# A change to a kernel

A Trainium2 kernel in raw Bass. Each change is traced through the code before it is run; then its result is given, and at the end why.

## The inputs

From the reference program:

~~~python
D_MODEL = 1024
BATCH = 1
SEQ = 256
DEPTH = 2
DEC_BATCH = 1
DEC_SEQ = 256
PAST_LEN = 128
N_EVEN = (DEPTH + 1) // 2
N_ODD = DEPTH // 2
EPS = 1e-6
SSD_HEADS = 16
SSD_HEAD_DIM = 64
SSD_INNER = SSD_HEADS * SSD_HEAD_DIM
SSD_GROUPS = 2
SSD_HPG = SSD_HEADS // SSD_GROUPS
SSD_STATE = 128
SSD_CONV = 3
SSD_CHUNK = 128
SSD_CONV_DIM = SSD_INNER + 2 * SSD_GROUPS * SSD_STATE
MLA_HEADS = 8
MLA_Q_LORA = 256
MLA_KV_LORA = 128
MLA_NOPE = 128
MLA_ROPE = 64
MLA_V = 128
MLA_QBLOCK = 128
ROPE_THETA = 10000.0
EVEN_IN = SSD_INNER + SSD_CONV_DIM + 2 * SSD_HEADS + MLA_Q_LORA + MLA_KV_LORA + MLA_ROPE
EVEN_MIX = SSD_INNER + MLA_HEADS * MLA_V
GLA_HEADS = 4
GLA_KEY = D_MODEL // 2
GLA_VAL = D_MODEL
GLA_HK = GLA_KEY // GLA_HEADS
GLA_HV = GLA_VAL // GLA_HEADS
GLA_GATE_RANK = 16
GLA_GATE_NORM = 16.0
GLA_CHUNK = 64
ODD_IN = 2 * GLA_KEY + 2 * GLA_VAL + 2 * GLA_GATE_RANK
D_FF = 2816
FFN_CONV = 3
kernel_name = 'hybrid_ssd_mla_gla_encoder'
~~~

The reference program's inputs, by name, type and shape:

~~~text
x_prompt: float32 [1, 256, 1024]
x_sample: float32 [1, 256, 1024]
hyb_w_in: float32 [1, 1024, 3040]
ssd_conv_w: float32 [1, 3, 1536]
ssd_conv_b: float32 [1, 1536]
ssd_a_log: float32 [1, 2, 16]
ssd_dt_bias: float32 [1, 2, 16]
ssd_d: float32 [1, 16]
ssd_norm_w: float32 [1, 1024]
mla_q_norm_w: float32 [1, 256]
mla_w_qb: float32 [1, 256, 1536]
mla_kv_norm_w: float32 [1, 128]
mla_w_kvb: float32 [1, 128, 2048]
hyb_w_out: float32 [1, 2048, 1024]
gla_w_in: float32 [1, 1024, 3104]
gla_w_gk2: float32 [1, 2, 16, 512]
gla_b_gk: float32 [1, 2, 512]
gla_norm_w: float32 [1, 256]
gla_w_out: float32 [1, 1024, 1024]
ffn_w_in: float32 [2, 1024, 5632]
ffn_conv_w: float32 [2, 3, 5632]
ffn_conv_b: float32 [2, 5632]
ffn_w_out: float32 [2, 2816, 1024]
norm_w: float32 [2, 4, 1024]
~~~

## The kernel

This version passes the check below. Parts that the changes do not touch are left out, as marked.

~~~python
from contextlib import ExitStack
import concourse.bass as bass
import numpy as np
from concourse import mybir
F32, F32R = mybir.dt.float32, mybir.dt.float32r
ACT, ALU, AX = mybir.ActivationFunctionType, mybir.AluOpType, mybir.AxisListType
P = 128
D = 1024
KD = D // P
SEQ, NREQ = 256, 2
T = SEQ * NREQ
NBLK = T // P
# ... lines 13 to 36 left out
    slot, after, loads, split_at = [], [], [], {}
# ... lines 38 to 57 left out
PAIRS = KD // 2
# ... lines 59 to 70 left out
def build_program(nc, x_in, w_stream, w_gk, params, consts, rope, glac, out):
    ctx = ExitStack()
    with ctx:
        sems = {}
        def sem(name):
            if name not in sems:
                sems[name] = ctx.enter_context(nc.semaphore(name))
            return sems[name]
        def sb(name, cols, dtype=F32, stack=ctx, parts=P):
            return stack.enter_context(nc.sbuf_tensor(name, [parts, cols], dtype))
        xres = sb("xres", KD * T)
# ... lines 82 to 89 left out
        rstd = sb("rstd", T)
# ... lines 91 to 103 left out
        small = sb("small", 16)
# ... lines 105 to 107 left out
        with ExitStack() as s:
            m_ffn = sb("m_ffn", KD * T, F32, s)
# ... lines 110 to 203 left out
        bank = [ctx.enter_context(nc.psum_tensor(f"bank{i}", [P, T], F32)) for i in range(8)]
        def ck(t, c, n=1):
            return t[:, bass.ds(c * T, n * T)]
        def ckr(t, c, r, n=1):
            return t[:].rearrange("p (c r s) -> p c r s", r=NREQ, s=SEQ)[:, c:c + n, r]
# ... lines 209 to 214 left out
        def req(ap):
            return ap.rearrange("p (r s) -> p r s", r=NREQ)
        PER_FFN = {"fin_u": 2 * FF, "fin_mid": 2 * FF, "fin_taps": 4 * FF, "fin_gelu": FF, "fin_prod": FF, "fin_hi": FF,
                   "fin_lo": FF}
        PER_OUT = {"out_m": lambda k: EARLY[k] + 2 * len(LATE[k]), "out_sq": lambda k: EARLY[k],
                   "out_acc": lambda k: EARLY[k] - 1, "out_late": lambda k: len(LATE[k]),
                   "out_lsq": lambda k: 2 * len(LATE[k])}
        PER_HALF = {name: NREQ for name in ("out_ss", "out_sd", "out_rs", "out_sp")}
        PER_HALF |= {"res_t": NREQ * PAIRS, "res_x": NREQ * PAIRS}
        PER_NORM = {"res_hi": NREQ * KD, "res_lo": NREQ * KD, "res_sq": NREQ * PAIRS, "res_red": NREQ, "res_ss": 1,
                    "res_sd": 1, "res_rs": 1, "res_sp": 1, "res_rstd": 1}
        def of(name, k):
            if name in PER_OUT:
                return sum(PER_OUT[name](q) for q in range(k))
            if name in PER_NORM:
                return PER_NORM[name] * (k + 1)
            return {**PER_FFN, **PER_HALF}[name] * k
# ... lines 232 to 236 left out
        def load(sp, f):
            name, u, k0, kts = BLOCKS[f]
            if f in (WIDE[0][0], WIDE[0][0] + 1):
                sp.wait_ge(sem("mla_o"), MHEADS)
            elif f in (WIDE[1][0], WIDE[1][0] + 1):
                sp.wait_ge(sem("gla_s"), 2 * GLA_HEADS)
            elif f >= SLOTS:
                sp.wait_ge(mm, AFTER[f] + 1)
            sp.dma_start(raw[SLOT[f]][:, 0:kts * P], w_stream[name][u][:, k0 * P:(k0 + kts) * P]).then_inc(
                raw_in[SLOT[f]], 16)
        def hi(act, f):
            s, n = SLOT[f], BLOCKS[f][3] * P
            act.wait_ge(raw_in[s], LOADS[f] * 16)
            nc.scalar.activation(whi[s][:, 0:n], raw[s][:, 0:n], ACT.Copy).then_inc(w_hi, 1)
# ... lines 251 to 267 left out
        def product(pe, f, out_ap, a_hi, a_lo, kts=None, k0=0, w0=0, start=True, stop=True, by_chunk=None, r=None,
# ... lines 269 to 272 left out
            for k in range(kts):
# ... lines 274 to 277 left out
                else:
                    ah, al = ckr(a_hi, k0 + k, r)[:, 0], ckr(a_lo, k0 + k, r)[:, 0]
# ... lines 280 to 295 left out
        def rstd_of(r):
            return of_request(bank[6 + r], r)
        def spread_tokens(out_ap, by_token, c0, n):
            for b in range(n):
                last = nc.tensor.matmul(out_ap[:, b * P:(b + 1) * P],
                                        by_token[:, c0 + b:c0 + b + 1].to_broadcast([P, P]), ident[:],
                                        start=True, stop=True)
            return last
        def pe_out(pe, k, a_of_block, first_by_chunk=None, first_beside=None, banks_free=None):
            name, per = OUT[k]
            base = BASE[name]
            for c in range(GROUPED.get(k, 0), EARLY[k]):
                if k in GROUPED:
                    pe.wait_ge(sem("out_m"), of("out_m", k) + c - GROUPED[k] + 1)
                elif c >= 2:
                    pe.wait_ge(sem("out_m"), of("out_m", k) + c - 1)
# ... lines 312 to 321 left out
            for r in range(NREQ):
                done = 0
                for c in LATE[k]:
                    if len(LATE[k]) > 1:
                        pe.wait_ge(sem("out_m"), of("out_m", k) + c - 1 + 2 * r)
                    else:
                        pe.wait_ge(sem("out_m"), of("out_m", k) + c - 1 + r)
# ... lines 329 to 347 left out
        def pe_out_spread(pe, k, r):
            pe.wait_ge(sem("out_rs"), of("out_rs", k) + r + 1)
            spread_tokens(rstd_of(r), small, 8 + 2 * r, 2).then_inc(sem("out_sp"), 1)
        def pe_group(pe, k, name, banks):
            base = BASE[name]
            for r in range(NREQ):
                for c in range(KD):
                    pe.wait_ge(sem("res_lo"), of("res_lo", k) + r * KD + c + 1)
                    for j in range(GROUP[k]):
                        if r == 0 and c == 0:
                            pe.wait_ge(w_lo, base + j + 1)
                        first, last = three(base + j, of_request(banks[j], r), ckr(xw_hi, c, r)[:, 0],
                                            ckr(xw_lo, c, r)[:, 0], c, c == 0, c == KD - 1)
# ... lines 361 to 372 left out
        def pe_res_spread(pe, k):
            pe.wait_ge(sem("ident_in"), 16)
            pe.wait_ge(sem("res_rs"), of("res_rs", k) + 1)
            spread_tokens(bank[6], small, 12, NBLK).then_inc(sem("res_sp"), 1)
        def act_out(act, k, m_tile, between=None):
            name, per = OUT[k]
            base = BASE[name]
            for c in range(EARLY[k]):
# ... lines 381 to 388 left out
                nc.scalar.activation(ck(m_tile, c), obank(k, c)[:], ACT.Copy,
                                     scale=prm("norm", m_norm(k) + c)).then_inc(sem("out_m"), 1)
            his(act, base + EARLY[k] * per)
            nc.scalar.activation(small[:, k + 1:k + 2], prm("eps"), ACT.Sqrt)
            def late(r):
                for i, c in enumerate(LATE[k]):
                    if r == 0:
                        act.wait_ge(sem("out_late"), of("out_late", k) + i + 1)
                    else:
                        act.wait_ge(mm, base + (c + 1) * per)
                    nc.scalar.activation(of_request(cbuf[2 + i], r), late_bank(k, c, r),
                                         ACT.Square).then_inc(sem("out_lsq"), 1)
                    nc.scalar.activation(ckr(m_tile, c, r)[:, 0], late_bank(k, c, r), ACT.Copy,
                                         scale=prm("norm", m_norm(k) + c)).then_inc(sem("out_m"), 1)
            def deviation(r):
                act.wait_ge(sem("out_ss"), of("out_ss", k) + r + 1)
                nc.scalar.activation(small[:, 8 + 2 * r:10 + 2 * r], bank[7][:, 2 * r:2 * r + 2], ACT.Sqrt,
                                     bias=prm("eps"), scale=1.0 / D).then_inc(sem("out_sd"), 1)
            late(0)
            deviation(0)
            if k < 3:
                act_res_high(act, k, 0, 0, 2 * TURN[k] - 2)
            late(1)
            if k < 3:
                act_res_high(act, k, 0, 2 * TURN[k] - 2, 2 * TURN[k])
            deviation(1)
            if between:
                between()
            if k < 3:
                act_res_high(act, k, 0, 2 * TURN[k], KD)
        def act_res_high(act, k, r, c0, c1):
            for c in range(c0, c1):
                act.wait_ge(sem("res_x"), of("res_x", k) + r * PAIRS + c // 2 + 1)
                nc.scalar.activation(ckr(xw_hi, c, r)[:, 0], ckr(xres, c, r)[:, 0], ACT.Copy,
                                     scale=prm("norm", x_norm(k) + c)).then_inc(sem("res_hi"), 1)
        def act_res_squares(act, k, r, sqx):
            for i in range(PAIRS):
                nc.scalar.activation(ckr(sqx, 2 * i, r, 2), ckr(xres, 2 * i, r, 2),
                                     ACT.Square).then_inc(sem("res_sq"), 1)
        def act_res_rstd(act, k, at):
            act.wait_ge(sem("res_ss"), of("res_ss", k) + 1)
            nc.scalar.activation(small[:, 12:16], bank[7][:, 4:8], ACT.Sqrt, bias=prm("eps"),
                                 scale=1.0 / D).then_inc(sem("res_sd"), 1)
            his(act, at)
            if k in (0, 2):
                his(act, at + 1)
            act.wait_ge(sem("res_sp"), of("res_sp", k) + 1)
            nc.scalar.activation(rstd[:], bank[6][:], ACT.Copy).then_inc(sem("res_rstd"), 1)
        def act_res(act, k, sqx):
            name, per = OUT[k]
            end = BASE[name] + KD * per
            act_res_squares(act, k, 0, sqx)
            act_res_high(act, k, 1, 0, KD)
            late = range(BASE[name] + EARLY[k] * per + 1, end + 1)
            his(act, late[0])
            act_res_squares(act, k, 1, sqx)
            for at in late[1:]:
                his(act, at)
            act_res_rstd(act, k, end + 1)
        def pool_add_square(pool, k, c):
            pool.wait_ge(sem("out_sq"), of("out_sq", k) + c + 1)
            if c > 1:
                pool.wait_ge(sem("out_acc"), of("out_acc", k) + c - 1)
            nc.gpsimd.tensor_tensor(sqacc[:], sqacc[:], cbuf[c % 2][:], ALU.add).then_inc(sem("out_acc"), 1)
        def pool_out(pool, k):
            name, per = OUT[k]
            base = BASE[name]
            for c in range(EARLY[k]):
                if c >= GROUPED.get(k, 0):
                    for at in range(base + (1 if k in GROUPED and c == GROUPED[k] else c * per), base + (c + 1) * per):
                        los(pool, at)
                if c:
                    pool_add_square(pool, k, c)
            for at in range(base + EARLY[k] * per, base + KD * per + 1):
                los(pool, at)
        def dve_res(dve, k, m_tile):
            def reciprocals(r):
                cols = slice(8 + 2 * r, 10 + 2 * r)
                dve.wait_ge(sem("out_sd"), of("out_sd", k) + r + 1)
                nc.vector.reciprocal(small[:, cols], small[:, cols]).then_inc(sem("out_rs"), 1)
            def scale(r, i):
                if i == 0:
                    dve.wait_ge(sem("out_sp"), of("out_sp", k) + r + 1)
                if i == PAIRS - 1:
                    dve.wait_ge(sem("out_m"), of("out_m", k) + EARLY[k] + len(LATE[k]) * (r + 1))
# ... lines 474 to 485 stand in the diff
                        scale(r, i + 1)
                    add(r, i)
                    if i < PAIRS - 1 and k < 3:
                        scale(r, i + 1)
                    if k < 3:
                        for c in (2 * i, 2 * i + 1):
                            dve_res_low(dve, k, r, c)
                    if r == 0 and i == TURN[k] - 1:
                        reciprocals(1)
        def dve_res_low(dve, k, r, c):
            dve.wait_ge(sem("res_hi"), of("res_hi", k) + r * KD + c + 1)
            nc.vector.scalar_tensor_tensor(out=ckr(xw_lo, c, r)[:, 0], in0=ckr(xres, c, r)[:, 0],
                                           scalar=prm("norm", x_norm(k) + c), in1=ckr(xw_hi, c, r)[:, 0].bitcast(F32),
                                           op0=ALU.mult, op1=ALU.subtract).then_inc(sem("res_lo"), 1)
        def dve_res_rstd(dve, k, sqx):
            for r in range(NREQ):
                dve.wait_ge(sem("res_sq"), of("res_sq", k) + (r + 1) * PAIRS)
                nc.vector.tensor_reduce(of_request(sqacc, r),
                                        sqx[:].rearrange("p (c r s) -> p r s c", c=KD, r=NREQ)[:, r], AX.X,
                                        ALU.add).then_inc(sem("res_red"), 1)
            dve.wait_ge(sem("res_sd"), of("res_sd", k) + 1)
            nc.vector.reciprocal(small[:, 12:16], small[:, 12:16]).then_inc(sem("res_rs"), 1)
            dve.wait_ge(sem("res_rstd"), of("res_rstd", k) + 1)
        def act_start(act):
            hi(act, 0)
            act.wait_ge(sem("par_in"), 16)
            for r in range(NREQ):
                for c in range(KD):
                    if c % 2 == 0:
                        act.wait_ge(sem(f"x_in{r * PAIRS + c // 2}"), 16)
                    nc.scalar.activation(ckr(xw_hi, c, r)[:, 0], ckr(xres, c, r)[:, 0], ACT.Copy,
                                         scale=prm("norm", x_norm(-1) + c)).then_inc(sem("res_hi"), 1)
            hi(act, 1)
            hi(act, 2)
            for r in range(NREQ):
                act_res_squares(act, -1, r, zbuf)
        def pool_start(pool):
            pool.wait_ge(w_lo, 2)
            lo(pool, nc.gpsimd, 2)
        def dve_start(dve):
            lo(dve, nc.vector, 0)
            for r in range(NREQ):
                for c in range(KD):
                    dve_res_low(dve, -1, r, c)
            lo(dve, nc.vector, 1)
        def pe_start(pe, banks):
            pe.wait_ge(sem("ones_set"), 1)
            for r in range(NREQ):
                product(pe, 0, of_request(banks[0], r), xw_hi, xw_lo, r=r, wait=r == 0, last_of_block=r == 1,
                        by_chunk=("res_lo", r * KD))
            for j in (1, 2):
                product(pe, j, banks[j][:], xw_hi, xw_lo)
        def dve_taps(dve, src, dst, w, n, of, center, taps, count):
            dve.wait_ge(sem(center), count + 1)
            nc.vector.scalar_tensor_tensor(out=req(dst[:])[:, :, 1:SEQ], in0=req(src[:])[:, :, 0:SEQ - 1],
                                           scalar=prm(w, of), in1=req(dst[:])[:, :, 1:SEQ], op0=ALU.mult,
                                           op1=ALU.add).then_inc(sem(taps), 1)
            dve.wait_ge(sem(taps), 2 * count + 1)
            nc.vector.scalar_tensor_tensor(out=req(dst[:])[:, :, 0:SEQ - 1], in0=req(src[:])[:, :, 1:SEQ],
                                           scalar=prm(w, of + 2 * n), in1=req(dst[:])[:, :, 0:SEQ - 1], op0=ALU.mult,
                                           op1=ALU.add).then_inc(sem(taps), 1)
        def scaled(dve, out_ap, src):
            return nc.vector.tensor_tensor(out_ap, src[:], rstd[:], ALU.mult)
        def fbank(j):
            return bank[(2 + j) % 6]
        def pe_fin(pe, l):
            base, k = BASE[f"fin{l}"], 2 * l
            g = GROUP[k]
            pe_group(pe, k, f"fin{l}", [fbank(j) for j in range(g)])
            for j in range(g, 2 * FF):
                if j >= 6:
                    pe.wait_ge(sem("fin_u"), of("fin_u", l) + j - 5)
                product(pe, base + j, fbank(j)[:], xw_hi, xw_lo,
                        beside={2: lambda: pe_res_sums(pe, k), 7: lambda: pe_res_spread(pe, k)} if j == g else None)
        def act_fin(act, l):
            base = BASE[f"fin{l}"]
            for t in range(FF):
                for u in range(2):
                    act.wait_ge(sem("fin_u"), of("fin_u", l) + 2 * t + u + 1)
                    if t:
# ... lines 566 to 577 left out
                nc.scalar.activation(ck(g_hi, t), cbuf[3][:], ACT.Copy).then_inc(sem("fin_hi"), 1)
        def dve_fin(dve, l):
# ... lines 580 to 584 left out
            for t in range(FF):
# ... lines 586 to 600 left out
                nc.vector.tensor_tensor(cbuf[3][:], cbuf[2][:], cbuf[1][:], ALU.mult).then_inc(
# ... lines 602 to 642 left out
        def act_hin(act):
# ... lines 644 to 684 left out
            for j in range(2 * Z0, 24):
                gate(j)
                i = j - TURN0
                if 0 <= i < NBLK:
                    act.wait_ge(sem("xs_T"), 2 * i + 1)
                    nc.scalar.activation(xtok[0][:, i * T:(i + 1) * T], bank[4][:],
                                         ACT.Copy).then_inc(sem("xtok_act"), 1)
# ... lines 692 to 746 left out
        group_rstd = [rstd, sqacc]
# ... lines 748 to 750 left out
        def act_dt(act):
# ... lines 752 to 756 left out
            nc.scalar.activation(small[0:64, 0:1], prm("alog")[0:64], ACT.Exp).then_inc(sem("dt_act"), 1)
# ... lines 758 to 768 left out
        def sp_reach(sp, c):
            if c == 0:
                sp.wait_ge(sem("dt_act"), 9)
                sp.dma_start(gt_rows, gt[:]).then_inc(sem("gt_out"), 16)
                sp.wait_ge(sem("gt_out"), 16)
            if c >= 2:
                sp.wait_ge(sem("ssd_far"), c - 1)
            for u in range(2):
                for d in range(2):
                    row, at = 32 * d + 2 * c + u, P * (1 - d)
                    to = req(reach[c % 2][u * HDIM:(u + 1) * HDIM, :])[:, :, at:at + P]
                    sp.dma_start(to, req(gt_rows[row:row + 1, :])[:, :, at:at + P].broadcast_to([HDIM, NREQ, P])).then_inc(
# ... lines 781 to 787 left out
        def dve_dt_first(dve):
            dve.wait_ge(sem("hin_u"), 1)
            nc.vector.tensor_scalar(dt_f, mq[0:64, 0:T], prm("dtb")[0:64], DT_LEAST, ALU.add, ALU.max).then_inc(
                sem("dt_dve"), 1)
        def dve_dt(dve, meanwhile):
# ... lines 793 to 798 left out
            step(nc.vector.tensor_tensor(dt_f, dt_f, cbuf[3][0:64, :], ALU.add))
            done(2)
            step(nc.vector.tensor_scalar(dta_f, dt_f, small[0:64, 0:1], -1.0, ALU.mult, ALU.mult))
            done(3)
            for r in range(NREQ):
                f = slice(r * SEQ, (r + 1) * SEQ)
                step(nc.vector.tensor_tensor_scan(out=sum_f[0:32, f], data0=ones[0:32, 0:SEQ], data1=dta_f[0:32, f],
                                                  initial=0.0, op0=ALU.mult, op1=ALU.add))
                step(nc.vector.tensor_tensor_scan(out=sum_f[32:64, f][:, ::-1], data0=ones[32:64, 0:SEQ],
                                                  data1=dta_f[32:64, f][:, ::-1],
                                                  initial=0.0, op0=ALU.mult, op1=ALU.add))
            meanwhile(0)
            done(7)
            for d in range(2):
                rows, at = slice(32 * d, 32 * d + 32), P - 1 + d
                total = req(sum_f[rows, :])
                step(nc.vector.tensor_tensor(req(a_f[rows, :]), total,
                                             total[:, :, at:at + 1].broadcast_to([32, NREQ, SEQ]), ALU.subtract))
# ... lines 817 to 826 left out
        def act_picks(act):
            act.wait_ge(sem("ident_in"), 16)
            act.wait_ge(sem("cst_in"), 16)
            for h in (slice(0, 64), slice(64, 128)):
                nc.scalar.activation(ident_r[h, :], ident[h, h], ACT.Copy).then_inc(sem("picks"), 1)
            nc.scalar.activation(eye_r[:], ident[:], ACT.Copy).then_inc(sem("picks"), 1)
            nc.scalar.activation(never_r[:], con("never", 2 * P), ACT.Copy).then_inc(sem("picks"), 1)
# ... lines 834 to 863 left out
        def dve_x_turn(dve, i):
# ... lines 865 to 870 left out
            nc.vector.tensor_tensor(by_head(wx[0], i), by_head(bank[4], 0), far_weight(i, 0), ALU.mult).then_inc(
# ... lines 872 to 876 left out
        def far_weight(i, half):
            at = i * P + 32 * (i % 2) + GHEADS * half
            return cols[:, at:at + GHEADS].unsqueeze(2).broadcast_to([P, GHEADS, HDIM])
        def pool_mask(pool, n):
# ... lines 881 to 883 left out
            nc.gpsimd.tensor_tensor(e.rearrange("p r (s x) -> p r s x", s=2), e.rearrange("p r (s x) -> p r s x", s=2),
                                    own[:, :, 0::3], ALU.mult).then_inc(sem("ssd_m"), 1)
        def pool_far(pool, i):
# ... lines 887 to 889 left out
            nc.gpsimd.tensor_tensor(by_head(wx[1], i), by_head(xtok[1], i), far_weight(i, 1), ALU.mult).then_inc(
# ... lines 891 to 893 left out
        def pool_ssd(pool):
            def add_square(c):
                pool.wait_ge(sem("ssd_sq"), c + 1)
                if c % 4:
# ... lines 898 to 900 left out
                    nc.gpsimd.tensor_tensor(acc[:], acc[:], sqbuf[c % 2][:], ALU.add).then_inc(sem("ssd_acc"), 1)
# ... lines 902 to 912 left out
        def dve_both_ways(dve, n):
            dve.wait_ge(sem("ssd_exp"), EXPS * (n + 1))
            nc.vector.tensor_tensor(ebuf[n % 4][:], ebuf[n % 4][:], abank(n, 1)[:], ALU.add).then_inc(
                sem("ssd_both"), 1)
        def dve_ssd(dve):
            def far_part(c):
                dve.wait_ge(sem("far_mm"), c + 1)
                dve.wait_ge(sem(f"reach_in{c % 2}"), 64 * (c // 2 + 1))
                nc.vector.tensor_tensor(bank[6][:], bank[6][:], reach[c % 2][:], ALU.mult).then_inc(sem("ssd_far"), 1)
            def skip(c):
                dve.wait_ge(sem("ssd_far"), c + 1)
                nc.vector.scalar_tensor_tensor(out=ck(xbc, c), in0=ck(xbc, c), scalar=prm("dskip", c),
                                               in1=bank[6][:], op0=ALU.mult, op1=ALU.add).then_inc(
                                                   sem("ssd_skip"), 1)
            def near_part(c):
                dve.wait_ge(sem("y_mm"), 2 * c + 2)
                dve.wait_ge(sem("ssd_skip"), c + 1)
                nc.vector.tensor_tensor(ck(xbc, c), ck(xbc, c), bank[4 + c % 2][:], ALU.add).then_inc(sem("ssd_y"), 1)
            def gated(c):
                dve.wait_ge(sem("ssd_y"), 2 * c + 1)
                nc.vector.tensor_tensor(ck(zbuf, c), ck(zbuf, c), ck(xbc, c), ALU.mult).then_inc(sem("ssd_y"), 1)
# ... lines 934 to 992 left out
        def dve_ssd_norm(dve, c):
            dve.wait_ge(sem("ssd_rs"), NBLK * (c // 4 + 1))
            nc.vector.tensor_tensor(ck(zbuf, c), ck(zbuf, c), group_rstd[c // 4][:], ALU.mult).then_inc(
                sem("ssd_n"), 1)
        def act_ssd_high(act, c):
            act.wait_ge(sem("ssd_n"), c + 1)
            nc.scalar.activation(ck(xw_hi, c), ck(zbuf, c), ACT.Copy, scale=prm("ssdn", c)).then_inc(
                sem("ssd_hi"), 1)
        def dve_ssd_low(dve, c):
            dve.wait_ge(sem("ssd_hi"), c + 1)
            nc.vector.scalar_tensor_tensor(out=ck(xw_lo, c), in0=ck(zbuf, c), scalar=prm("ssdn", c),
                                           in1=ck(xw_hi, c).bitcast(F32), op0=ALU.mult,
                                           op1=ALU.subtract).then_inc(sem("ssd_lo"), 1)
        def pe_spread(pe, n, first=False):
# ... lines 1007 to 1013 left out
            for d in range(2):
                pick = ident_r[:, 32 * d + n:32 * d + n + 1].to_broadcast([P, P])
                nc.tensor.matmul(abank(v, d)[:].rearrange("p (b x) -> p b x", b=NBLK), never_r[:, d * P:(d + 1) * P],
                                 eye_r[:].unsqueeze(1).broadcast_to([P, NBLK, P]), start=True, stop=False)
# ... lines 1018 to 1079 left out
        def dve_mla_scale(dve):
            for i in range(3):
                dve.wait_ge(sem("mla_rs"), min(i, 1) + 1)
                nc.vector.tensor_tensor(ck(mq, 1 + i), ck(mq, 1 + i), cbuf[2 + min(i, 1)][:],
                                        ALU.mult).then_inc(sem("mla_n"), 1)
        def act_mla_prep(act):
            act.wait_ge(sem("mla_n"), 3)
            act.wait_ge(sem("ssd_y"), 8)
            for i in range(2):
                nc.scalar.activation(ck(qn_hi, i), ck(mq, 2 + i), ACT.Copy, scale=prm("qn", i)).then_inc(
                    sem("mla_hi"), 1)
            act.wait_ge(sem("ssd_y"), 12)
            nc.scalar.activation(ckv_hi[:], ck(mq, 1), ACT.Copy, scale=prm("kvn")).then_inc(sem("mla_hi"), 1)
        def dve_mla_low(dve):
            for i, (dst, src, w) in enumerate(((ck(qn_lo, 0), ck(qn_hi, 0), prm("qn", 0)),
# ... lines 1095 to 1097 left out
                nc.vector.scalar_tensor_tensor(out=dst, in0=ck(mq, 1 + (i + 1) % 3), scalar=w, in1=src.bitcast(F32),
                                               op0=ALU.mult, op1=ALU.subtract).then_inc(sem("mla_lo"), 1)
# ... lines 1100 to 1103 left out
        def dve_mla_rotated(dve):
            dve.wait_ge(sem("rope_in"), 16)
            dve.wait_ge(sem("mla_kr"), 1)
            for i in range(2):
                nc.vector.tensor_tensor(kr_part[i][:], bank[2 + i][:], cosin[:, i * T:(i + 1) * T],
                                        ALU.mult).then_inc(sem("mla_kd"), 1)
        def dve_mla_prep(dve):
            dve.wait_ge(sem("mla_kd"), 2)
            dve.wait_ge(sem("ssd_y"), 16)
            for u in range(2):
                on = slice(64 * u, 64 * u + 64)
                nc.vector.tensor_tensor(kre[u][on, :], kr_part[0][on, :], kr_part[1][on, :],
                                        ALU.add).then_inc(sem("mla_kd"), 1)
# ... lines 1117 to 1256 left out
        def act_mla(act):
            base = BASE["mla"]
            def copy(i, e):
# ... lines 1260 to 1269 left out
                nc.scalar.activation(out_ap, bank[(0, 1, 0, v_bank(i, 1), 1, 0)[e]][:], ACT.Copy).then_inc(
# ... lines 1271 to 1281 left out
            def turned(n):
# ... lines 1283 to 1285 left out
                nc.scalar.activation(probT[:, 0:T], bank[4][:], ACT.Copy).then_inc(sem("mla_pT_act"), 1)
            def outs(n):
                act.wait_ge(sem("mla_o"), n + 1)
                nc.scalar.activation(ck(co_hi, n), bank[6 + n % 2][:], ACT.Copy).then_inc(sem("mla_ohi"), 1)
# ... lines 1290 to 1323 left out
        def dve_mla(dve):
# ... lines 1325 to 1327 left out
            def rope_cos(i):
# ... lines 1329 to 1331 left out
                nc.vector.tensor_tensor(qr[:], ubuf[0][:], cosin[:, 0:T], ALU.mult).then_inc(sem("mla_qr"), 1)
            def rotated(i):
                dve.wait_ge(sem("mla_g"), mla_part(i, "rot"))
                nc.vector.tensor_tensor(ubuf[1][:], bank[4 if i else 3][:], cosin[:, T:2 * T], ALU.mult).then_inc(sem("mla_qr"), 1)
                dve.wait_ge(sem("mla_qr"), 3 * i + 2)
                nc.vector.tensor_tensor(qr[:], qr[:], ubuf[1][:], ALU.add).then_inc(sem("mla_qr"), 1)
            def top(n):
                u = n % 2
                for r in range(NREQ):
                    dve.wait_ge(sem("mla_s"), 2 * n + r + 1)
                    nc.vector.tensor_reduce(stat[:, 16 * u + 2 * r:16 * u + 2 * r + 2], req(bank[2 + r][:]), AX.X,
                                            ALU.max).then_inc(sem("mla_mx"), 1)
                dve.wait_ge(sem("mla_mx"), 2 * n + 2)
                nc.vector.tensor_scalar(stat[:, 16 * u + 4:16 * u + 8], stat[:, 16 * u:16 * u + 4], -QSCALE, None,
                                        ALU.mult).then_inc(sem("mla_nm"), 1)
            def norm(n):
# ... lines 1348 to 1353 left out
                nc.vector.tensor_tensor(pr, pr, stat[:, 16 * u + 12:16 * u + 16].unsqueeze(2).broadcast_to(
                    [P, 4, SEQ]), ALU.mult).then_inc(sem("mla_p"), 1)
# ... lines 1356 to 1440 left out
        def act_gla_loads(act):
            act.wait_ge(sem("out_m"), of("out_m", 2))
# ... lines 1443 to 1445 left out
        def act_gin(act):
# ... lines 1447 to 1466 left out
            for t in range(G0, 12):
                for u in range(2):
# ... lines 1469 to 1472 left out
                    if u == 0:
                        act.wait_ge(sem("v_T"), 2 * (t - G0) + 1)
                        nc.scalar.activation(vtok[:, (t - G0) * D:(t - G0) * D + T], bank[2][:], ACT.Copy).then_inc(
# ... lines 1476 to 1479 left out
        def dve_carries(dve):
# ... lines 1481 to 1495 left out
            def add(d, to, a, c, x, n=1):
                ins = nc.vector.tensor_tensor(pairs[:, d, :, to:to + n], pairs[:, d, :, a:a + n],
                                              chunks[:, d, :, c, x:x + 1].broadcast_to([P, GLA_HEADS * NREQ, n]),
                                              ALU.add)
                ins.then_inc(sem("carry_set"), 1 if n == 1 else 2)
            add(0, 1, 0, 1, CH - 1)
            add(1, 2, 0, 2, 0)
            dve.wait_ge(sem("carry_set"), 14)
            add(0, 3, 1, 2, CH - 1, 2)
            add(1, 4, 1, 1, 0, 2)
        def dve_gin(dve):
            base = BASE["gin"]
            def part(d):
                def body(t, ft):
                    for u in range(2):
                        dve.wait_ge(mm, base + 2 * t + u + 2)
                        scaled(dve, ck(gqkv, 2 * t + u), gbank(1 + 2 * t + u)).then_inc(sem("gin_u"), 1)
                        if u == (t < 3):
# ... lines 1514 to 1516 left out
                            nc.vector.tensor_scalar(ubuf[0][:], bank[4][:], prm("bgk", t), 0.0, ALU.add,
# ... lines 1518 to 1523 left out
                    nc.vector.tensor_tensor_scan(out=way(d, gl[:, bass.ds(t * T, T)]),
                                                 data0=way(d, gmask[:, d:d + T]), data1=way(d, ubuf[0][:]),
                                                 initial=0.0, op0=ALU.mult, op1=ALU.add).then_inc(
# ... lines 1527 to 1598 left out
        def dve_keys(dve, n):
# ... lines 1600 to 1614 left out
            for to, c in ((own, slice(first, first + 3)),
                          (kks(n)[:, :, other * step:other * step + CH].unsqueeze(2), slice(other, other + 1))):
                nc.vector.tensor_tensor(to, k[:, :, c], e[:, :, c], ALU.mult).then_inc(sem("gla_kk"), 1)
            dve.wait_ge(sem("gla_kk"), 5 * n + 2)
            carries = carries_of(hd, d)
            for c in range(NCH):
                if cross(d, c):
# ... lines 1622 to 1624 left out
                    by = carries[:, :, j:j + m].unsqueeze(3).broadcast_to([P, NREQ, m, CH])
                    nc.vector.tensor_tensor(to, own[:, :, s0 - first:s0 - first + m], by,
                                            ALU.mult).then_inc(sem("gla_kk"), 1)
        def carries_of(hd, d):
            return carry[:].rearrange("p (m r j) -> p m r j", r=NREQ, j=8)[:, d * GLA_HEADS + hd]
        def pool_queries(pool, n):
# ... lines 1631 to 1635 left out
            nc.gpsimd.tensor_tensor(qt[n % 4][:], ck(gqkv, hd), qt[n % 4][:], ALU.mult).then_inc(sem("gla_q"), 1)
# ... lines 1637 to 1640 left out
            nc.gpsimd.tensor_tensor(qx[n % 4][:].rearrange("p (r c x) -> p r c x", r=NREQ, x=CH),
                                    qt[n % 4][:].rearrange("p (r c x) -> p r c x", r=NREQ, x=CH)[:, :, c0:c0 + 2],
                                    carries_of(hd, d)[:, :, 6:8].unsqueeze(3).broadcast_to([P, NREQ, 2, CH]),
                                    ALU.mult).then_inc(sem("gla_q"), 1)
# ... lines 1645 to 1648 left out
        def pe_gla(pe):
# ... lines 1650 to 1694 left out
            def spread(hd):
# ... lines 1696 to 1698 left out
                spread_tokens(rstd_bank(hd), gsum, hd * NBLK, NBLK).then_inc(sem("gla_spread"), 1)
# ... lines 1700 to 1733 left out
        def act_gla(act):
            def cross_scores(hd, d):
# ... lines 1736 to 1738 left out
                for r in range(NREQ):
                    at = (2 * r + d) * SEQ + (1 - d) * P
                    nc.scalar.activation(att[hd % 2][:, at:at + P],
                                         sbank(d, r)[:, d * SEQ + (1 - d) * P:d * SEQ + (2 - d) * P],
                                         ACT.Copy, scale=QG).then_inc(sem("gla_att_b" if d else "gla_att_f"), 1)
            def outs(hd):
                for w in range(2):
                    act.wait_ge(sem("gla_o"), 2 * hd + w + 1)
                    nc.scalar.activation(ck(gqkv, 8 + 2 * hd + w), bank[5 + w][:], ACT.Copy).then_inc(
# ... lines 1748 to 1757 left out
            def high(hd):
                for c in (2 * hd, 2 * hd + 1):
                    act.wait_ge(sem("gla_fin"), 2 * c + 2)
                    nc.scalar.activation(ck(xw_hi, c), ck(gg, c), ACT.Copy).then_inc(sem("gla_hi"), 1)
            nc.scalar.activation(small[:, 5:6], prm("eps"), ACT.Exp)
# ... lines 1763 to 1790 left out
        def dve_gla(dve):
            dve.wait_ge(mm, BASE["gin"] + 25)
            def gated(hd):
                dve.wait_ge(sem("gla_spread"), hd + 1)
                for w in range(2):
# ... lines 1796 to 1798 left out
                    nc.vector.scalar_tensor_tensor(out=ubuf[w][:], in0=ck(gqkv, 8 + c), scalar=prm("glan", w),
                                                   in1=rstd_bank(hd)[:], op0=ALU.mult, op1=ALU.mult).then_inc(
                                                       sem("gla_fin"), 1)
                    dve.wait_ge(sem("gla_fin"), 2 * c + 1)
                    nc.vector.tensor_tensor(ck(gg, c), ck(gg, c), ubuf[w][:], ALU.mult).then_inc(sem("gla_fin"), 1)
            def blocks(ap):
                return ap.rearrange("p (b x) -> p b x", x=P)[:, 0::3]
            def own_scores(hd, d):
# ... lines 1807 to 1809 left out
                mask = tri[:, d * P:(d + 1) * P].unsqueeze(1).broadcast_to([P, 2, P])
                scores = [blocks(att[hd % 2][:, r * T:(r + 1) * T]) for r in range(NREQ)]
                other = [blocks(sbank(d, r)[:]) for r in range(NREQ)]
                for r in range(NREQ):
                    nc.vector.tensor_tensor((other if d else scores)[r], blocks(sbank(d, r)[:]), mask,
                                            ALU.mult).then_inc(sem("gla_db" if d else "gla_df"), 1)
                if d:
                    dve.wait_ge(sem("gla_db"), 2 * hd + 2)
                    dve.wait_ge(sem("gla_df"), 2 * hd + 2)
                    for r in range(NREQ):
                        nc.vector.tensor_tensor(scores[r], scores[r], other[r], ALU.add).then_inc(sem("gla_dg"), 1)
            def reciprocals(hd):
                at = slice(hd * NBLK, (hd + 1) * NBLK)
                dve.wait_ge(sem("gla_sd"), hd + 1)
                nc.vector.reciprocal(gsum[:, at], gsum[:, at]).then_inc(sem("gla_rs"), 1)
            def low(hd):
                if hd == 1:
                    dve.wait_ge(sem("gla_lo"), 2)
                dve.wait_ge(sem("gla_o"), 2 * hd + 2)
                for c in (2 * hd, 2 * hd + 1):
                    dve.wait_ge(sem("gla_hi"), c + 1)
                    nc.vector.tensor_tensor(ck(xw_lo, c), ck(gg, c), ck(xw_hi, c).bitcast(F32),
                                            ALU.subtract).then_inc(sem("gla_lo"), 1)
            own_scores(0, 0)
            own_scores(0, 1)
            dve_zero_keys(dve, 3)
            dve_keys(dve, 3)
            own_scores(1, 0)
            dve_keys(dve, 4)
            dve_keys(dve, 5)
            own_scores(1, 1)
            own_scores(2, 0)
            dve_keys(dve, 6)
            dve_keys(dve, 7)
            own_scores(2, 1)
            reciprocals(0)
            own_scores(3, 0)
            own_scores(3, 1)
            gated(0)
            reciprocals(1)
            gated(1)
            reciprocals(2)
            low(1)
            gated(2)
            reciprocals(3)
            low(2)
            gated(3)
            low(3)
        def pool_gla(pool):
            def squares(hd):
                pool.wait_ge(sem("gla_osq"), 2 * hd + 2)
                s0, s1 = gsq[2 * (hd % 2)], gsq[2 * (hd % 2) + 1]
                nc.gpsimd.tensor_tensor(s0[:], s0[:], s1[:], ALU.add).then_inc(sem("gla_sq"), 1)
            for n in (4, 5):
                pool_queries(pool, n)
            squares(0)
            for n in (6, 7):
                pool_queries(pool, n)
            squares(1)
            squares(2)
            pool.wait_ge(sem("gla_s"), 8)
            for c in range(2):
                pool.wait_ge(sem("gla_hi"), c + 1)
                nc.gpsimd.tensor_tensor(ck(xw_lo, c), ck(gg, c), ck(xw_hi, c).bitcast(F32),
                                        ALU.subtract).then_inc(sem("gla_lo"), 1)
            lo(pool, nc.gpsimd, BASE["gout"] + 3)
            squares(3)
            for f in (4, 5):
                lo(pool, nc.gpsimd, BASE["gout"] + f)
        block = ctx.enter_context(nc.Block())
        @block.sync
        def _(sp):
            load(sp, 0)
            for r in range(NREQ):
                for i in range(PAIRS):
                    at = (r * KD + 2 * i) * SEQ
                    sp.dma_start(ckr(xres, 2 * i, r, 2), x_in[:, at:at + 2 * SEQ].rearrange(
                        "p (c s) -> p c s", s=SEQ)).then_inc(sem(f"x_in{r * PAIRS + i}"), 16)
            load(sp, 1)
            load(sp, 2)
            sp.dma_start(ident[:], consts[:, 0:P]).then_inc(sem("ident_in"), 16)
            for f in range(3, TOTAL):
                if f == BASE["hin"] + 16:
                    sp_reach(sp, 0)
                    sp_reach(sp, 1)
                if f == REACH_AT:
                    for c in range(2, KD):
                        sp_reach(sp, c)
# ... lines 1898 to 1904 stand in the diff
        def _(act):
            act.dma_start(par[:], params).then_inc(sem("par_in"), 16)
            act_start(act)
            act.dma_start(cst[:], consts[:, P:NCONST]).then_inc(sem("cst_in"), 16)
            act.dma_start(cosin[:], rope).then_inc(sem("rope_in"), 16)
            act_hin(act)
            act_ssd(act)
            act_mla(act)
            act_out(act, 0, m_hyb)
            act_res(act, 0, m_hyb)
            act_fin(act, 0)
            act_out(act, 1, m_ffn, between=lambda: act_gla_loads(act))
            act_res(act, 1, sqx_ffn)
            act_gin(act)
            act_gla(act)
            act_out(act, 2, m_gla)
# ... lines 1921 to 1926 stand in the diff
            pool_hin(pool)
            pool_ssd(pool)
            pool_mla(pool)
            pool_out(pool, 0)
            pool_fin(pool, 0)
            pool_out(pool, 1)
            pool_gin(pool)
            pool_gla(pool)
# ... lines 1935 to 1940 stand in the diff
            dve.wait_ge(sem("ones_set"), 1)
            dve_start(dve)
            dve.wait_ge(sem("ident_in"), 16)
            dve_res_rstd(dve, -1, zbuf)
            dve_hin(dve)
            dve_ssd(dve)
            dve_mla(dve)
            dve_res(dve, 0, m_hyb)
            dve_res_rstd(dve, 0, m_hyb)
            dve_fin(dve, 0)
            dve_res(dve, 1, m_ffn)
            dve_res_rstd(dve, 1, sqx_ffn)
            dve_gin(dve)
            dve_gla(dve)
            dve_res(dve, 2, m_gla)
            dve_res_rstd(dve, 2, m_gla)
            dve_fin(dve, 1)
            dve_res(dve, 3, m_ffn)
        @block.tensor
        def _(pe):
            pe_hin(pe)
            pe_ssd(pe)
            last_values = pe_mla(pe)
            pe_out(pe, 0, lambda b: (co_hi, co_lo, 0, None) if b else (xw_hi, xw_lo, 0, None),
                   first_by_chunk=(("ssd_lo", 0), ("mla_olo", 0)), first_beside=last_values)
            pe_fin(pe, 0)
            pe_out(pe, 1, ffn_operand(0), banks_free=("fin_u", of("fin_u", 0) + 2 * FF - 3))
            pe_gin(pe)
            pe_gla(pe)
            pe_out(pe, 2, lambda b: (xw_hi, xw_lo, 0, None))
            pe_fin(pe, 1)
            pe_out(pe, 3, ffn_operand(1), banks_free=("fin_u", of("fin_u", 1) + 2 * FF - 3))
            pe_out_sums(pe, 3, 1)
            pe_out_spread(pe, 3, 1)
def _tiles(w, cols):
    kt = w.shape[0] // P
    return w[:, cols].reshape(kt, P, -1, P).transpose(2, 1, 0, 3)
def _by_chunk(v):
    return v.reshape(-1, P).T
def _layout(i):
    a = np.arange
    f32 = np.float32
    sample = {}
    x = np.concatenate([i["x_prompt"][0], i["x_sample"][0]], 0)
    sample["x"] = x.T.reshape(KD, P, NREQ, SEQ).transpose(1, 2, 0, 3).reshape(P, KD * T)
    dt0, q0, kv0 = 2560, 2592, 2848
    kr0 = kv0 + P
    misc = np.concatenate([dt0 + a(16), kr0 + a(16), dt0 + 16 + a(16), kr0 + a(16), kr0 + a(ROPE)])
    cols = np.concatenate([misc, kv0 + a(P), q0 + a(QLORA), 1024 + a(1536), a(1024)])
    sample["hin"] = _tiles(i["hyb_w_in"][0], cols)
    qb, kvb = i["mla_w_qb"][0], i["mla_w_kvb"][0]
    queries, keys = [], []
    for h in range(0, MHEADS, 2):
        q_at, kv_at = h * (NOPE + ROPE), h * 2 * P
        nope = [q_at + a(P), q_at + NOPE + ROPE + a(P)]
        rope = np.concatenate([q_at + NOPE + a(ROPE), q_at + 2 * NOPE + ROPE + a(ROPE)])
        queries.append(np.concatenate([_tiles(qb, c)[0] for c in (*nope, rope)], 1))
        keys.append(np.concatenate([kvb[:, kv_at + o:kv_at + o + P].reshape(P, 1, P) for o in (0, 2 * P, P, 3 * P)], 1))
    sample["mla"] = np.concatenate([np.stack(queries), np.stack(keys)], 2)
    sample["hout"] = _tiles(i["hyb_w_out"][0], a(D)).reshape(KD, P, 2, KD, P).transpose(0, 2, 1, 3, 4)
    for l in range(2):
        inner = np.stack([a(FF * P).reshape(FF, P), FF * P + a(FF * P).reshape(FF, P)], 1).reshape(-1)
        sample[f"fin{l}"] = _tiles(i["ffn_w_in"][l], inner)
        sample[f"fout{l}"] = _tiles(i["ffn_w_out"][l], a(D))
    lr0 = 3072
    lr = np.tile(lr0 + a(32), 4)
    sample["gin"] = _tiles(i["gla_w_in"][0], np.concatenate([lr, a(2048), 2048 + a(1024)]))
    sample["gout"] = _tiles(i["gla_w_out"][0], a(D))
    for n, c, k in STREAM:
        sample[n] = np.ascontiguousarray(sample[n]).reshape(c // len(k), P, sum(k) * P)
    wgk = np.zeros((P, 2, 4 * P), f32)
    for d in range(2):
        for part in range(3):
            wgk[32 * part + 16 * d:32 * part + 16 * d + 16, d] = i["gla_w_gk2"][0, d]
    sample["wgk"] = wgk.reshape(P, -1)
    par = np.zeros((P, NPARAM), f32)
    def put(name, v, rows=slice(None)):
        par[rows, PCOLS[name]:PCOLS[name] + v.shape[1]] = v
    put("norm", _by_chunk(i["norm_w"]))
    put("cw", _by_chunk(i["ssd_conv_w"][0]))
    put("cb", _by_chunk(i["ssd_conv_b"][0]))
    for d in range(2):
        rows = slice(32 * d, 32 * d + 16)
        put("dtb", i["ssd_dt_bias"][0].reshape(2, 16, 1)[d], rows)
        put("alog", i["ssd_a_log"][0].reshape(2, 16, 1)[d], rows)
    put("dskip", _by_chunk(np.repeat(i["ssd_d"][0], HDIM)))
    put("ssdn", _by_chunk(i["ssd_norm_w"][0]))
    put("qn", _by_chunk(i["mla_q_norm_w"][0]))
    put("kvn", _by_chunk(i["mla_kv_norm_w"][0]))
    put("bgk", _by_chunk(i["gla_b_gk"][0]))
    put("glan", _by_chunk(i["gla_norm_w"][0]))
    for l in range(2):
        put(f"fw{l}", _by_chunk(i["ffn_conv_w"][l]))
        put(f"fb{l}", _by_chunk(i["ffn_conv_b"][l]))
    put("eps", np.full((P, 1), EPS, f32))
    sample["par"] = par
    return sample
def _constants():
    f32 = np.float32
    n = np.arange(P)
    eye = np.eye(P, dtype=f32)
    up = (n[None, :] >= n[:, None]).astype(f32)
    never = f32(NEVER) * np.concatenate([1 - up.T, 1 - up], 1)
    half = n % ROPE
    rot = np.zeros((P, P), f32)
    src = np.where(half < ROPE // 2, n + ROPE // 2, n - ROPE // 2)
    rot[src, n] = np.where(half < ROPE // 2, -1, 1)
    dup = np.zeros((P, P), f32)
    dup[64 + half, n] = 1
    selrot = np.zeros((P, P), f32)
    selrot[64 + src % ROPE, n] = np.where(half < ROPE // 2, -1, 1)
    cst = np.concatenate([eye, never, rot, dup, selrot], 1)
    inv = (f32(1.0) / (f32(10000.0) ** (np.arange(0, ROPE, 2, dtype=f32) / f32(ROPE)))).astype(f32)
    ang = np.arange(SEQ, dtype=f32)[:, None] * inv[None, :]
    table = [np.tile(np.tile(t(ang).T.astype(f32), (4, 1)), (1, NREQ)) for t in (np.cos, np.sin)]
    gmask = np.tile((np.arange(T + CH) % CH != 0).astype(f32), (P, 1))
    return cst, np.concatenate(table, 1), np.concatenate([gmask, f32(QG) * up, f32(QG) * up.T], 1)
# ... lines 2058 to 2074 left out
~~~

## The check

Each version is built for the chip and then run in the instruction-level simulator with its race detector on. The run must end, and the outputs must be finite and agree with the reference within bounds. A version can fail by a data race, a semaphore race, a deadlock, NaN or inf, wrong values, a read of memory that it has not written, or a refusal by the build. The simulator fills memory that was never written with NaN and refuses most reads of bytes that still belong to an earlier tile.

## Change 1, to the kernel above

~~~diff
--- before.py
+++ after.py
@@ -474,12 +474,25 @@
                 m = ckr(m_tile, 2 * i, r, 2)
                 nc.vector.tensor_tensor(m, m, rstd_of(r).unsqueeze(1).broadcast_to([P, 2, SEQ]),
                                         ALU.mult).then_inc(sem("res_t"), 1)
+            def last(i):
+                m, at = ckr(m_tile, 2 * i, 1, 2), req(bank[i][:])
+                if i == 0:
+                    dve.wait_ge(sem("out_sp"), of("out_sp", k) + 2)
+                nc.vector.tensor_tensor(at, m, rstd_of(1).unsqueeze(1).broadcast_to([P, 2, SEQ]),
+                                        ALU.mult).then_inc(sem("res_t"), 1)
+                dve.wait_ge(sem("res_t"), of("res_t", k) + PAIRS + i + 1)
+                x = ckr(xres, 2 * i, 1, 2)
+                nc.vector.tensor_tensor(x, x, at, ALU.add).then_inc(sem("res_x"), 1)
             def add(r, i):
                 dve.wait_ge(sem("res_t"), of("res_t", k) + r * PAIRS + i + 1)
                 x = ckr(xres, 2 * i, r, 2)
                 nc.vector.tensor_tensor(x, x, ckr(m_tile, 2 * i, r, 2), ALU.add).then_inc(sem("res_x"), 1)
             reciprocals(0)
             for r in range(NREQ):
+                if k == 3 and r == 1:
+                    for i in range(PAIRS - 1):
+                        last(i)
+                    break
                 scale(r, 0)
                 for i in range(PAIRS):
                     if i < PAIRS - 1 and k == 3:
@@ -1898,7 +1911,10 @@
                 load(sp, f)
             for r in range(NREQ):
                 for i in range(PAIRS):
-                    sp.wait_ge(sem("res_x"), of("res_x", 3) + r * PAIRS + i + 1)
+                    if r == NREQ - 1 and i == PAIRS - 1:
+                        sp.wait_ge(sem("last_x"), 1)
+                    else:
+                        sp.wait_ge(sem("res_x"), of("res_x", 3) + r * PAIRS + i + 1)
                     sp.dma_start(ckr(out, 2 * i, r, 2), ckr(xres, 2 * i, r, 2)).then_inc(sem("out_stored"), 16)
             sp.wait_ge(sem("out_stored"), NREQ * PAIRS * 16)
         @block.scalar
@@ -1921,6 +1937,8 @@
             act_res(act, 2, m_gla)
             act_fin(act, 1)
             act_out(act, 3, m_ffn)
+            act.wait_ge(sem("out_sp"), of("out_sp", 3) + 2)
+            nc.scalar.activation(rstd[:, 0:SEQ], rstd_of(1), ACT.Copy).then_inc(sem("last_rstd"), 1)
         @block.gpsimd
         def _(pool):
             pool_start(pool)
@@ -1935,6 +1953,13 @@
             pool_out(pool, 2)
             pool_fin(pool, 1)
             pool_out(pool, 3)
+            m, x = (ckr(t, KD - 2, 1, 2) for t in (m_ffn, xres))
+            pool.wait_ge(sem("out_m"), of("out_m", 4))
+            pool.wait_ge(sem("last_rstd"), 1)
+            nc.gpsimd.tensor_tensor(m, m, rstd[:, 0:SEQ].unsqueeze(1).broadcast_to([P, 2, SEQ]), ALU.mult).then_inc(
+                sem("last_t"), 1)
+            pool.wait_ge(sem("last_t"), 1)
+            nc.gpsimd.tensor_tensor(x, x, m, ALU.add).then_inc(sem("last_x"), 1)
         @block.vector
         def _(dve):
             nc.vector.memset(ones[:], 1.0).then_inc(sem("ones_set"), 1)
~~~

### Trace

1. The hunks, in order.
 - `dve_res`: new `last(i)`. It reads `m_tile` request 1 and `rstd_of(1)` (bank 7, columns 256 to 511), writes `bank[i]` for i = 0, 1, 2, then adds into `xres`. It uses `res_t`, `res_x` and `out_sp`. The k = 3, r = 1 loop becomes `last(0..2)` and `break`.
 - sync: the final store waits on `last_x` >= 1.
 - scalar: a wait on `out_sp`, then a copy of `rstd_of(1)` into `rstd[:, 0:SEQ]`, incrementing `last_rstd`.
 - gpsimd: two operations on chunks 6 and 7 of request 1 of `m_ffn` and `xres`, using `last_t` and `last_x`.

2. Counts in `last`. PAIRS = 4. `of("res_t", 3)` = 8 * 3 = 24, and request 0 brings it to 28. `last(0)` waits for 29, its own increment; `last(1)` for 30; `last(2)` for 31. Each is met by the operation just before it, so the read of the bank follows its write. `res_x` goes 29, 30, 31 in the same way, and sync waits for 29, 30 and 31 for i = 0, 1, 2. The value 32 no longer occurs, and no printed line asks for it at k = 3: `dve_res_low` and `act_res_high` run only for k < 3.

3. Does the `break` drop a needed step? `reciprocals(1)` is called under `r == 0`, so it still runs. The removed `scale(1, 3)` carried the wait on `out_m` for every late chunk. Its work moved to gpsimd, which waits for `of("out_m", 4)`, the sum of `EARLY[q] + 2 * len(LATE[q])` over all four phases. That is the same full count. For chunks 0 to 5, the request-0 pass waits at i = 3 for `EARLY + len(LATE)`, after every early chunk has been written. Closed.

4. Shapes and operand rules. `at = req(bank[i][:])` is [128, 2, 256], as are `m` and the broadcast. The multiply has one PSUM input, `rstd_of(1)`, and an fp32 PSUM output. The add has `x` in SBUF and `at` in PSUM, again one PSUM input. The Trainium skill's PSUM page allows VectorE one tensor input from PSUM and 4-byte writes there. The gpsimd operations touch only `m_ffn`, `xres` and `rstd`, all SBUF. Legal.

5. Are banks 0 to 2 free when DVE writes them? `obank` and `late_bank` are not printed, so take the worst case, that they cover these banks. `last(0)` waits for `out_sp` = 6 + 2 = 8. That increment is on the PE spread of request 1, which follows `out_rs` = 8, `reciprocals(1)`, `out_sd` = 8 and `deviation(1)`. On the scalar queue `deviation(1)` stands behind `late(1)`, the last reader of output banks, and that engine is strict FIFO. On PE, `pe_out_spread(pe, 3, 1)` is the last call of the block, and matmuls complete in order. So earlier bank traffic has finished, and nothing later uses banks 0 to 2 but DVE.

6. The scalar tail. `out_sp` reaches 7 for request 0 and 8 for request 1, so the wait is satisfiable. `rstd` was last read by DVE in `dve_fin(dve, 1)`, which precedes `reciprocals(1)` on DVE; the chain to `out_sp` = 8 orders the overwrite after that read.

7. What else touches bank 7 once `out_sp` reaches 8? Two engines do, each released by the same value:
 - scalar: `nc.scalar.activation(rstd[:, 0:SEQ], rstd_of(1), ACT.Copy)`;
 - DVE: `nc.vector.tensor_tensor(at, m, rstd_of(1)...)`, three times.
 Both read bank 7, columns 256 to 511, on all 128 partitions. Does any line put one before the other? DVE waits in `last` on `out_sp` and its own `res_t`; it never waits for `last_rstd`. The scalar queue waits on `out_sp` only, and `last_rstd` is waited on by gpsimd alone. No edge exists in either direction.

8. Is read against read harmless? As plain bytes it is. The Trainium skill's PSUM page says otherwise for the bank: every pairing of different engines among TensorE writes and ScalarE or VectorE accesses on one bank and quadrant raises `PSUM_COLLISION`, with ScalarE reading beside VectorE reading named explicitly, and such reads mostly return wrong data. All four quadrants are shared here. DVE may still be finishing request 0 when `out_sp` reaches 8, which could delay `last(0)` past the copy, but no semaphore ensures that. If both are idle, they start together.

9. Could the old code have had the same pair? There, `rstd_of(1)` at k = 3 had one reader, DVE, and `deviation(1)`, which reads bank 7, precedes the spread through `out_sd`, `out_rs` and `out_sp`. Request 0 sits in bank 6. The scalar reader of bank 7 during DVE's reads is new.

10. The gpsimd tail. `m` was written by scalar, covered by `out_m`. `xres` chunks 6 and 7 of request 1 were last written by DVE at k = 2, ordered through `reciprocals(1)`, PE, scalar and `last_rstd`. `last_t` separates the two gpsimd operations. DVE no longer touches these chunks of request 1, and the store waits on `last_x`. Chunks 6 and 7 are disjoint from `last(2)`'s 4 and 5. Each new semaphore has one increment and matching waits for 1, so the counts match and no ambiguous wait arises.

11. Weighing. Values, counts, operands and the gpsimd hand-off hold. The one open place is bank 7: ScalarE's copy and DVE's three multiplies are unordered on the same bank and quadrants, a bank conflict under the cited rule. The doubt is whether the detector counts two reads as a conflict, or only pairs with a write; if the latter, nothing else found would stop the kernel. The forecast is a PSUM bank conflict reported as a race.

Verdict before the run: it fails with a data race (chance of passing: 36 in 100).

### Result

The version failed with a data race.

~~~text
PsumBankConflict: PSUM bank conflict (core 0): Activation READ(bank7) and the earlier DVE READ(bank7) both use PSUM bank 7, partitions 0-31, and nothing orders them: the earlier instruction is DVE instruction #894 and engine Activation is only synchronized with DVE instructions through #893.
Prior Instruction I-5079 : DVE TensorTensor wait:S[out_sp]>=8 out=[dt.float32@bank0_set:[[512, 128], [1, 512]]] in=[dt.float32@m_ffn_set+256:[[4096, 128], [512, 2], [1, 256]], dt.float32@bank7_set+256:[[512, 128], [0, 2], [1, 256]]] op=AluOpType.mult  update:S[res_t]++1
Current Instruction I-2465 : ACT Activation wait:S[out_sp]>=8 out=[dt.float32@rstd_set:[[512, 128], [1, 256]]] in=[dt.float32@bank7_set+256:[[512, 128], [1, 256]], 0, 1, 0] func=ActivationFunctionType.Copy  update:S[last_rstd]++1
~~~

## Trying a fix

Step 7 found this fault. I-5079 is `last(0)`'s multiply, DVE #894; I-2465 is the copy into `rstd`. Both wait only for `out_sp` >= 8 and read bank 7. `last(0)` must additionally wait for `last_rstd`, which also orders the multiplies of `last(1)` and `last(2)`.

~~~diff
--- before.py
+++ after.py
@@ -479,4 +479,5 @@
                 if i == 0:
                     dve.wait_ge(sem("out_sp"), of("out_sp", k) + 2)
+                    dve.wait_ge(sem("last_rstd"), 1)
                 nc.vector.tensor_tensor(at, m, rstd_of(1).unsqueeze(1).broadcast_to([P, 2, SEQ]),
                                         ALU.mult).then_inc(sem("res_t"), 1)
~~~

The copy increments `last_rstd` on completion, so all three DVE reads of bank 7 follow it. The scalar queue waits for nothing that `last` produces, so no cycle arises, and the single increment matches the wait for 1. The remaining risk is a second fault in the gpsimd tail or the writes to banks 0 to 2, whose earlier users are partly unprinted; steps 5 and 10 make that unlikely. Chance of passing: 88 in 100.

The patched version passed the check.

The run confirms that the added wait on `last_rstd` closes the conflict and that no second fault stood behind it in the simulator; the patched version was not run on a chip. It cures the fault: the copy now completes before the first multiply of `last`. It gives up the overlap of that copy with `last(0)`, and makes the `out_sp` wait there redundant. The change's split between DVE and gpsimd stays; no run tested its hunks alone.

## Why change 1 failed

The deciding rule, on the Trainium skill's PSUM page, is that two engines may not access one bank and quadrant at the same time, two reads included. Before the change DVE was the only reader of `rstd_of(1)` in this window, so the spread's `out_sp` was order enough. On trn2 that page measured ScalarE reading beside VectorE reading as raising `PSUM_COLLISION`, mostly with wrong data, so the failing version could end in that error on a chip if the reads overlap (not run).

The trace in hindsight. The forecast of the trace was right, by the true cause. One aside in step 8 is likely false: "DVE may still be finishing request 0 when `out_sp` reaches 8". The message has Activation synchronized through the DVE instruction directly before `last(0)`'s first, so request 0 was already done; the trace could not see `TURN[3]`. Steps 5 and 6 rest partly on left-out lines (`obank`, `late_bank`, `dve_fin`). The counts in steps 2 and 5 hold. Step 11's doubt, whether two reads count, is settled by the message: they do.

To carry over. When a change gives a second engine an access to a PSUM bank, check that waits order it against every other engine's access to that bank and quadrant, reads included, and note that two waits on the same value order nothing between the waiters.
